# A change to a kernel

A Trainium2 kernel in Tile. Each change is traced through the code before it is run; then its result is given, and at the end why.

## The inputs

From the reference program:

~~~python
D_MODEL = 1024
BATCH = 1
SEQ = 512
DEPTH = 1
CHUNK = 64
EPS = 1e-6
NEG_INF = -1e30
ATT_HEADS = 8
ATT_HEAD_DIM = 64
ATT_WIDTH = ATT_HEADS * ATT_HEAD_DIM
LEFT_CHUNKS = 8
BAND_CHUNKS = LEFT_CHUNKS + 1
BAND = BAND_CHUNKS * CHUNK
REL_MAX = 128
REL_BUCKETS = (CHUNK - 1) + REL_MAX + 1
SSM_WIDTH = D_MODEL - ATT_WIDTH
SSM_GROUP = 16
SSM_GROUPS = SSM_WIDTH // SSM_GROUP
SSM_STATE = 64
MIX_WIDTH = ATT_WIDTH + SSM_WIDTH
IN_WIDTH = 3 * ATT_WIDTH + SSM_WIDTH
MEM_LEN = 256
MEM_HEADS = 4
MEM_HEAD_DIM = D_MODEL // MEM_HEADS
PEER_HEADS = 8
PEER_KEYS = 128
PEER_EXPERTS = PEER_KEYS * PEER_KEYS
PEER_TOPK = 16
PEER_QDIM = 256
PEER_BLOCK = 128
kernel_name = 'hybrid_chunkattn_s5_peer_block'
~~~

The reference program's inputs, by name, type and shape:

~~~text
x: float32 [1, 512, 1024]
mem: float32 [1, 256, 1024]
norm_mix_g: float32 [1, 1024]
w_in: float32 [1, 1024, 2048]
att_q_g: float32 [1, 64]
att_k_g: float32 [1, 64]
rel_bias: float32 [1, 8, 192]
ssm_lam_re: float32 [1, 32, 64]
ssm_lam_im: float32 [1, 32, 64]
ssm_log_step: float32 [1, 32]
ssm_b_re: float32 [1, 32, 64, 16]
ssm_b_im: float32 [1, 32, 64, 16]
ssm_c_re: float32 [1, 32, 16, 64]
ssm_c_im: float32 [1, 32, 16, 64]
ssm_d: float32 [1, 32, 16]
ssm_w_glu: float32 [1, 512, 512]
ssm_b_glu: float32 [1, 512]
att_out_g: float32 [1, 512]
ssm_out_g: float32 [1, 512]
w_out: float32 [1, 1024, 1024]
norm_mem_g: float32 [1, 1024]
norm_memkv_g: float32 [1, 1024]
w_mem_q: float32 [1, 1024, 1024]
w_mem_k: float32 [1, 1024, 1024]
w_mem_v: float32 [1, 1024, 1024]
mem_q_g: float32 [1, 256]
mem_k_g: float32 [1, 256]
w_mem_o: float32 [1, 1024, 1024]
norm_peer_g: float32 [1, 1024]
w_peer_q: float32 [1, 1024, 2048]
peer_keys: float32 [1, 8, 2, 128, 128]
peer_u: float32 [1, 16384, 1024]
peer_v: float32 [1, 16384, 1024]
~~~

## The kernel

This version passes the check below. Parts that the changes do not touch are left out, as marked.

~~~python
from contextlib import ExitStack
import numpy as np
import concourse.bass as bass
import concourse.tile as tile
from concourse import mybir
from concourse.masks import make_identity
F32 = mybir.dt.float32
F32R = mybir.dt.float32r
BF16 = mybir.dt.bfloat16
FP16 = mybir.dt.float16
I32 = mybir.dt.int32
U32 = mybir.dt.uint32
AF = mybir.ActivationFunctionType
OP = mybir.AluOpType
AX = mybir.AxisListType
PSUM = bass.MemoryType.PSUM
DRAM = bass.MemoryType.DRAM
EPS = 1e-6
NEG = -1e30
NEG_BIG = -3.0e38
TWO_PI = 6.283185307179586
C1 = 6.28125
C2 = 0.0019350051879882812
C3 = TWO_PI - C1 - C2
MAGIC = 12582912.0
VEC = {}
_o = 0
for _n, _w in (("gatt", 4), ("gssm", 4), ("bglu", 4), ("gmq", 2), ("gmk", 2), ("gaq", 1), ("gak", 1),
               ("lstep", 16), ("lre", 16), ("lim", 16)):
    VEC[_n] = (_o, _w)
    _o += _w
NVEC = _o
NB8 = 10
PLAN = 'im012kK34g5v6V7'
POG = 0
LK = "v"
LV = "gv"
LO = "gv"
LM = "g"
LG = "v"
LQ = "g"
NSB = 3
NPT = 3
QT = 'ggaaagga'
NT_ = "s"
OT = "ss"
BANKS = {"g": 2, "s": 2, "a": 4}
class Ctx:
    pass
def setup(tc, es):
    c = Ctx()
    c.alt = 0
    c.nc = nc = tc.nc
    c.V, c.S, c.G, c.P = nc.vector, nc.scalar, nc.gpsimd, nc.tensor
    pool = lambda n, **k: es.enter_context(tc.tile_pool(name=n, **k))
    c.cp, c.ps, c.wp, c.tp, c.dr = (pool("cp", bufs=1), pool("ps", bufs=1, space=PSUM), pool("wp", bufs=1),
                                    pool("tmp", bufs=2), pool("dr", bufs=1, space=DRAM))
    V, S, G, P = c.V, c.S, c.G, c.P
    c.ident = c.cp.tile([128, 128], F32, name="ident")
    make_identity(nc, c.ident)
    c.eps = c.cp.tile([128, 1], F32, name="eps")
    G.memset(c.eps, EPS)
    c.ones = c.cp.tile([128, 2], F32, name="ones")
    G.memset(c.ones, 1.0)
    c.mhalf = c.cp.tile([128, 4], F32, name="mhalf")
    G.memset(c.mhalf, -0.5)
    c.X0 = c.cp.tile([128, 1024], F32, name="X0")
    c.h2 = c.dr.tile([4, 128, 1024], F32, name="h2")
    def pst(tag, name):
        return c.ps.tile([128, 512], F32, tag="ps" + tag, name=name, bufs=BANKS[tag])
    def t2(name, w=512, dt=F32):
        return c.tp.tile([128, w], dt, tag="t2", name=name, bufs=6)
    def t4(name, dt=F32, w=1024):
        return c.tp.tile([128, w], dt, tag="t4", name=name, bufs=4)
    def small(name, shape, dt=F32, bufs=4):
        return c.tp.tile(shape, dt, tag=name, name=name, bufs=bufs)
    def p8(shape, name, dt):
        return c.cp.tile(shape, dt, tag="p8", name=name, bufs=4)
    def vc(name, i=None):
        o, w = VEC[name]
        return c.vec[:, o:o + w] if i is None else c.vec[:, o + i:o + i + 1]
    def load_split(src, leng=None):
        if isinstance(leng, str):
            c.alt += 1
            leng = None if leng[c.alt % len(leng)] == "v" else G
        sh = list(src.shape)
        raw = c.wp.tile(sh, F32, tag="wraw", name="wraw", bufs=3)
        nc.sync.dma_start(raw, src)
        hi = c.wp.tile(sh, F32R, tag="whi", name="whi", bufs=4)
        lo = c.wp.tile(sh, F32R, tag="wlo", name="wlo", bufs=4)
        S.activation(hi, raw, AF.Copy)
        leng = leng or V
        ins = leng.tensor_tensor(lo, raw, hi, op=OP.subtract).ins
        if leng is G:
            c.lo_ins = ins
        c.split_ins = ins
        return hi, lo
    def rpow(dst, src, scale):
        n = src.shape[1]
        v = small("rv", [128, 4])
        V.tensor_scalar(v[:, :n], src, scale, EPS, op0=OP.mult, op1=OP.add)
        G.tensor_tensor(dst, v[:, :n], c.mhalf[:, :n], op=OP.pow)
    def mm3(out, lhs, rhs, first, last):
        P.matmul(out, lhs[0], rhs[0], start=first, stop=False)
        P.matmul(out, lhs[0], rhs[1], start=False, stop=False)
        P.matmul(out, lhs[1], rhs[0], start=False, stop=last)
    def gemmT(out, src, XT, leng=None):
        w = load_split(src, leng)
        for k in range(8):
            mm3(out, [t[:, k] for t in w], [t(k) for t in XT], k == 0, k == 7)
    def gemmT2(outs, srcs, XT, halves, leng=None):
        ws = [load_split(s, leng) for s in srcs]
        for h in halves:
            t_ = slice(h * 256, h * 256 + 256)
            for out, w in zip(outs, ws):
                for k in range(8):
                    mm3(out[:, t_], [t[:, k] for t in w], [t(k)[:, t_] for t in XT], k == 0, k == 7)
    def gemmN(srcs, XT, blocks, evac, k0=0, leng=None):
        ws = [[load_split(s, leng or G) for s in col] for col in srcs]
        for b in blocks:
            for ct, col in enumerate(ws):
                pv = pst("g", "pv")
                nk = 2 * len(col)
                for k in range(nk):
                    mm3(pv, [t(k0 + k)[:, b * 128:(b + 1) * 128] for t in XT], [t[:, k % 2] for t in col[k // 2]],
                        k == 0, k == nk - 1)
                evac(b, ct, pv)
    def gemmK(srcs, XT, blocks, evac, tag="g", leng=None):
        pvs = [pst(tag, "pv") for _ in blocks]
        for i, s in enumerate(srcs):
            w = load_split(s, leng or G)
            for b, pv in zip(blocks, pvs):
                for k in range(2):
                    mm3(pv, [t(2 * i + k)[:, b * 128:(b + 1) * 128] for t in XT], [t[:, k] for t in w],
                        i == 0 and k == 0, i == len(srcs) - 1 and k == 1)
        for b, pv in zip(blocks, pvs):
            evac(b, 0, pv)
    def norm_T(src, blocks, gain, hl, keep=None, gb=None):
        if gb is None:
            gb = t4("gb")
            nc.sync.dma_start(gb, gain.partition_broadcast(128))
        for b in blocks:
            xn = t4("xn")
            ss = small("nss", [128, 2])
            S.activation(xn, src(b), AF.Square, accum_out=ss[:, 0:1])
            rpow(ss[:, 1:2], ss[:, 0:1], 1.0 / 1024)
            V.scalar_tensor_tensor(xn, src(b), ss[:, 1:2], gb, op0=OP.mult, op1=OP.mult)
            if keep:
                keep(b, xn)
            for half in range(2):
                pt = pst("s", "ntp")
                for q in range(4):
                    k = half * 4 + q
                    P.transpose(pt[:, q * 128:(q + 1) * 128], xn[:, k * 128:(k + 1) * 128], c.ident)
                pt3 = pt.rearrange("p (k t) -> p k t", k=4)
                hi, lo = hl[0].part(half, b), hl[1].part(half, b)
                S.activation(hi, pt3, AF.Copy)
                c.nt_ins = V.tensor_tensor(lo, pt3, hi, op=OP.subtract).ins
    for f in (pst, t2, t4, small, p8, vc, load_split, rpow, mm3, gemmT, gemmT2, gemmN, gemmK, norm_T):
        setattr(c, f.__name__, f)
    return c
class Rows:
    def __init__(self, make, name, w=512):
        self.make, self.name, self.w, self.n, self.tl = make, name, w, 2048 // w, {}
    def tile(self, i):
        if i not in self.tl:
            self.tl[i] = self.make([128, self.n, self.w], f"{self.name}{i}", F32R)
        return self.tl[i]
    def __call__(self, k):
        return self.tile(k // self.n)[:, k % self.n]
    def part(self, half, b):
        k = half * 4
        return self.tile(k // self.n)[:, k % self.n:k % self.n + 4, b * 128:(b + 1) * 128]
def pair(make, name, w=512):
    return Rows(make, name + "h", w), Rows(make, name + "l", w)
def front(tc, I, c):
    nc, V, S, G, P, cp, tp = c.nc, c.V, c.S, c.G, c.P, c.cp, c.tp
    pst, t2, t4, small, vc, rpow, mm3, gemmT, gemmN, norm_T = (
        c.pst, c.t2, c.t4, c.small, c.vc, c.rpow, c.mm3, c.gemmT, c.gemmN, c.norm_T)
    ident, ones, load_split = c.ident, c.ones, c.load_split
    with tc.tile_pool(name="f1", bufs=1) as f1:
        def b8(shape, name, dt=F32):
            return f1.tile(shape, dt, tag="b8", name=name, bufs=NB8)
        def fx(name, shape, dt=F32):
            return f1.tile(shape, dt, name=name)
        c.vec = fx("vec", [128, NVEC])
        xr = I["x"].rearrange("(b p) d -> b p d", p=128)
        def load_x(h, gb=None):
            for b in range(4):
                nc.sync.dma_start(h[b // 2][:, b % 2], xr[b])
                if b == 0 and gb is not None:
                    nc.sync.dma_start(gb, I["gmix"].partition_broadcast(128))
            return lambda b: h[b // 2][:, b % 2]
        gb = b8([128, 1024], "gb")
        h = [b8([128, 2, 1024], f"h{i}") for i in range(2)]
        x = load_x(h, gb)
        tab = b8([128, 8, 256], "tab")
        s5 = tab[:, 0:4].rearrange("p a (g c) -> p a g c", g=16)
        Bb = tab[:, 4:6].rearrange("p a (g c) -> p a g c", g=16)
        nci = tab[:, 6].rearrange("p (g c) -> p g c", g=16)
        AR = tab[:, 7, 0:128].rearrange("p (a g j) -> p a g j", a=2, g=16)
        XT = pair(c.p8, "XT")
        norm_T(x, range(4), None, XT, gb=gb)
        Us = c.dr.tile([4, 512, 128], F32, name="Us")
        Ug = b8([128, 16, 128], "Ug")
        pus = [pst("g", "pu") for _ in range(2)]
        c.gemmT2(pus, [I["w_u"][m] for m in range(2)], XT, (0, 1), G)
# ... lines 208 to 211 left out
        for m in range(4):
            if m < 2:
                pu = pus[m]
            else:
                pu = pst("g", "pu")
                gemmT(pu, I["w_u"][m], XT, V)
            uT = t2("uT").rearrange("p (j c) -> p j c", j=4)
            S.activation(uT, pu.rearrange("p (c j) -> p j c", j=4), AF.Copy)
            nc.sync.dma_start(Us[:, m * 128:(m + 1) * 128, :].rearrange("j p c -> p j c"), uT)
        for a in range(2):
# ... lines 222 to 227 left out
        T = G.tensor_tensor
        def cmul(T, or_, oi, ar, ai, br, bi, t0, t1):
            T(t0, ar, br, op=OP.mult)
            T(t1, ai, bi, op=OP.mult)
            T(or_, t0, t1, op=OP.subtract)
            T(t0, ar, bi, op=OP.mult)
            T(t1, ai, br, op=OP.mult)
            T(oi, t0, t1, op=OP.add)
        step, th, mg, n_, r_, den = sc[0], sc[1], sc[2], sc[3], sc[4], sc[5]
        lr, li = vc("lre"), vc("lim")
        S.activation(step, vc("lstep"), AF.Exp)
        V.tensor_tensor(th, li, step, op=OP.mult)
        V.tensor_tensor(mg, lr, step, op=OP.mult)
# ... lines 241 to 255 left out
        V.tensor_tensor(a_r, mg, rho_r, op=OP.mult)
        V.tensor_tensor(a_i, mg, rho_i, op=OP.mult)
        zr = n_
        V.tensor_scalar(zr, a_r, 1.0, None, op0=OP.subtract)
        V.tensor_tensor(den, lr, lr, op=OP.mult)
        V.tensor_tensor(r_, li, li, op=OP.mult)
        V.tensor_tensor(den, den, r_, op=OP.add)
        V.reciprocal(den, den)
        t0, t1 = sc[6], sc[7]
        V.tensor_tensor(t0, zr, lr, op=OP.mult)
        V.tensor_tensor(t1, a_i, li, op=OP.mult)
        V.tensor_tensor(t0, t0, t1, op=OP.add)
        V.tensor_tensor(fr, t0, den, op=OP.mult)
        V.tensor_tensor(t0, a_i, lr, op=OP.mult)
        V.tensor_tensor(t1, zr, li, op=OP.mult)
        V.tensor_tensor(t0, t0, t1, op=OP.subtract)
        V.tensor_tensor(fi, t0, den, op=OP.mult)
        sm0, sm1 = [tab[:, 7, o:o + 64].rearrange("p (g j) -> p g j", g=16) for o in (128, 192)]
        for p_ in (1, 2):
            sh = [128, 16, p_]
            cmul(V.tensor_tensor, AP_r[:, :, p_ + 1:2 * p_ + 1], AP_i[:, :, p_ + 1:2 * p_ + 1],
                 AP_r[:, :, 1:1 + p_], AP_i[:, :, 1:1 + p_],
                 AP_r[:, :, p_:p_ + 1].broadcast_to(sh), AP_i[:, :, p_:p_ + 1].broadcast_to(sh),
                 sm0[:, :, :p_], sm1[:, :, :p_])
        V.tensor_tensor(mag4, mg, mg, op=OP.mult)
        V.tensor_tensor(mag4, mag4, mag4, op=OP.mult)
        u0, u1 = [t4(n)[:, :256].rearrange("p (g c) -> p g c", g=16) for n in ("u0", "u1")]
        cmul(T, Bb[:, 0], Bb[:, 1], fr.unsqueeze(2).broadcast_to([128, 16, 16]),
             fi.unsqueeze(2).broadcast_to([128, 16, 16]), s5[:, 0], s5[:, 1], u0, u1)
        BB = c.X0.rearrange("p (a g c) -> p a g c", a=2, g=16)
        G.memset(BB, 0.0)
        for g in range(2):
            G.tensor_copy(BB[64 * g:64 * g + 64, :, :, 16 * g:16 * g + 16], Bb[64 * g:64 * g + 64])
        G.tensor_scalar(nci, s5[:, 3], -1.0, None, op0=OP.mult)
        CAr, CAi = b8([128, 16, 128], "CAr"), b8([128, 16, 128], "CAi")
        sh4 = [128, 16, 4, 16]
        def diag(T, dst, x, y, op):
            for a in range(2):
                r = slice(64 * a, 64 * a + 64)
                G.memset(dst[r, :, 64 * (1 - a):64 * (1 - a) + 64], 0.0)
                T(dst[r, :, r].rearrange("p g (j c) -> p g j c", j=4), x[r], y[r], op=op)
        def w4(n, g=16):
            return t4(n)[:, :g * 64].rearrange("p (g j c) -> p g j c", g=g, j=4)
        cr, ci = [v.unsqueeze(2).broadcast_to(sh4) for v in (s5[:, 2], nci)]
        pr, pi = [v[:, :, 0:4].unsqueeze(3).broadcast_to(sh4) for v in (AP_r, AP_i)]
        w0, w1 = w4("w0"), w4("w1")
        V.tensor_tensor(w0, cr, pr, op=OP.mult)
        V.tensor_tensor(w1, ci, pi, op=OP.mult)
        diag(V.tensor_tensor, CAr, w0, w1, OP.add)
        w0, w1 = w4("w0"), w4("w1")
        V.tensor_tensor(w0, cr, pi, op=OP.mult)
        V.tensor_tensor(w1, ci, pr, op=OP.mult)
# ... lines 308 to 315 left out
        def square_unit():
            V.tensor_tensor(s0, r4[:, 0], r4[:, 0], op=OP.mult)
            V.tensor_tensor(s1, r4[:, 1], r4[:, 1], op=OP.mult)
            V.tensor_tensor(nr, r4[:, 0], r4[:, 1], op=OP.mult)
            V.tensor_tensor(r4[:, 0], s0, s1, op=OP.subtract)
            V.tensor_scalar(r4[:, 1], nr, 2.0, None, op0=OP.mult)
            V.tensor_tensor(s0, r4[:, 0], r4[:, 0], op=OP.mult)
            V.tensor_tensor(s1, r4[:, 1], r4[:, 1], op=OP.mult)
            V.tensor_tensor(s0, s0, s1, op=OP.add)
            V.tensor_scalar(s0, s0, -0.5, 1.5, op0=OP.mult, op1=OP.add)
            V.tensor_tensor(r4[:, 0], r4[:, 0], s0, op=OP.mult)
            V.tensor_tensor(r4[:, 1], r4[:, 1], s0, op=OP.mult)
        for _ in range(2):
            square_unit()
        Tr, Ti = b8([128, 16, 128], "Tr"), b8([128, 16, 128], "Ti")
        V.memset(Tr[:, :, 0:1], 1.0)
        V.memset(Ti[:, :, 0:1], 0.0)
        n = 1
        while n < 128:
            tt0, tt1 = [t4(n__)[:, :16 * n].rearrange("p (g c) -> p g c", g=16) for n__ in ("tt0", "tt1")]
            sh = [128, 16, n]
            cmul(V.tensor_tensor, Tr[:, :, n:2 * n], Ti[:, :, n:2 * n], Tr[:, :, 0:n], Ti[:, :, 0:n],
                 r4[:, 0].unsqueeze(2).broadcast_to(sh), r4[:, 1].unsqueeze(2).broadcast_to(sh), tt0, tt1)
            if n < 64:
                square_unit()
            n *= 2
        def make_Mn(hf):
            s_ = slice(hf * 8, hf * 8 + 8)
            T = V.tensor_tensor if hf == 0 else G.tensor_tensor
            sh = [128, 8, 4, 16]
            w2 = lambda n: t2(n).rearrange("p (g j c) -> p g j c", g=8, j=4)
            m_ = [t4(f"Mn{hf}").rearrange("p (g n) -> p g n", g=8) for _ in range(2)]
            br, bi = [Bb[:, h, s_].unsqueeze(2).broadcast_to(sh) for h in range(2)]
            ar, ai = [AR[:, h, s_].unsqueeze(3).broadcast_to(sh) for h in range(2)]
            w0, w1 = w2("w0"), w2("w1")
            T(w0, br, ar, op=OP.mult)
# ... lines 352 to 356 left out
            diag(T, m_[1], w0, w1, OP.add)
            return m_
        Mn = make_Mn(0)
        id2 = fx("id2", [32, 2, 16])
        nc.sync.dma_start(id2, I["id2"])
        Kc = b8([32, 16, 128], "Kc")
        Mx = b8([128, 16, 128], "Mx")
        def local():
            G.memset(Mx, 0.0)
            dd = t4("dd")[:32, :512].rearrange("p (g a c) -> p g a c", g=16, a=2)
            shd = [32, 16, 2, 16]
            G.tensor_tensor(dd, id2.unsqueeze(1).broadcast_to(shd),
                            dsk.unsqueeze(2).unsqueeze(3).broadcast_to(shd), op=OP.mult)
            for q in range(4):
                pt = pst("a", "kps")
                for z in range(4):
                    o = pt[:32, z * 128:(z + 1) * 128]
                    P.matmul(o, BB[:, 0, q * 4 + z], CAr[:, q * 4 + z], start=True, stop=False)
                    P.matmul(o, BB[:, 1, q * 4 + z], CAi[:, q * 4 + z], start=False, stop=True)
                S.activation(Kc[:, q * 4:q * 4 + 4].rearrange("p a b -> p (a b)"), pt[:32, :], AF.Copy)
            k0 = Kc.rearrange("p g (a j c) -> p g a j c", a=2, j=4)[:, :, :, 0]
            V.tensor_tensor(k0, k0, dd, op=OP.add)
            for a in range(2):
                for j in range(4):
                    r = 64 * a + 16 * j
                    (nc.sync if j % 2 else nc.scalar).dma_start(
                        Mx[r:r + 16, :, r:64 * a + 64], Kc[16 * a:16 * a + 16, :, 64 * a:64 * a + 64 - 16 * j])
        def min_T(hf, Mn):
            m_ = [t4("MT").rearrange("p (g n) -> p g n", g=8) for _ in range(2)]
            for h in range(2):
                for q in range(2):
                    pt = pst("a", "mtp")
                    for z in range(4):
                        P.transpose(pt[:, z * 128:(z + 1) * 128],
                                    Mn[h][:, q * 4 + z], ident)
                    S.activation(m_[h][:, q * 4:q * 4 + 4].rearrange("p a b -> p (a b)"), pt, AF.Copy)
            return m_
        XX = []
        def a2(name):
            return f1.tile([128, 512], F32, tag="asb", name=name, bufs=NSB)
        def p2(name):
            return f1.tile([128, 512], F32, tag="apt", name=name, bufs=NPT)
        def scan(q, MT):
            pb = [pst("s", "pb") for _ in range(2)]
            s_ = slice(q * 4, q * 4 + 4)
            v3 = lambda a: a.rearrange("p (g c) -> p g c", g=4)
            for h in range(2):
                for z in range(4):
                    P.matmul(pb[h][:, z * 128:(z + 1) * 128], MT[h][:, q % 2 * 4 + z], Ug[:, q * 4 + z], start=True, stop=True)
            X = t4("XX").rearrange("p (h g c) -> p h g c", h=2, g=4)
            XX.append(X)
            G.memset(X[:, :, :, 0:1], 0.0)
            br, bi = v3(pb[0]), v3(pb[1])
            tr, ti = Tr[:, s_], Ti[:, s_]
            x0, x1, zr_, zi_ = [v3(f(n_)) for n_, f in (("x0", p2), ("x1", p2), ("zr", a2), ("zi", a2))]
            V.tensor_tensor(x0, br, tr, op=OP.mult)
            V.tensor_tensor(x1, bi, ti, op=OP.mult)
            V.tensor_tensor(zr_, x0, x1, op=OP.add)
            V.tensor_tensor(x0, bi, tr, op=OP.mult)
            V.tensor_tensor(x1, br, ti, op=OP.mult)
            V.tensor_tensor(zi_, x0, x1, op=OP.subtract)
            for z in (zr_, zi_):
                for g in range(4):
                    V.tensor_tensor_scan(z[:, g], mag4[:, q * 4 + g:q * 4 + g + 1].broadcast_to([128, 128]), z[:, g], 0.0,
                                         op0=OP.mult, op1=OP.add)
            n_ = slice(0, 127)
            T = V.tensor_tensor
            T(x0, zr_, tr, op=OP.mult)
            T(x1, zi_, ti, op=OP.mult)
            T(X[:, 0, :, 1:128], x0[:, :, n_], x1[:, :, n_], op=OP.subtract)
            T(x0, zr_, ti, op=OP.mult)
            T(x1, zi_, tr, op=OP.mult)
            T(X[:, 1, :, 1:128], x0[:, :, n_], x1[:, :, n_], op=OP.add)
        def readout(q):
            py = pst("s", "py")
            for z in range(4):
                g = q * 4 + z
                X = XX[q]
                o = py[:, z * 128:(z + 1) * 128]
                P.matmul(o, Mx[:, g], Ug[:, g], start=True, stop=False)
                P.matmul(o, CAr[:, g], X[:, 0, z], start=False, stop=False)
                P.matmul(o, CAi[:, g], X[:, 1, z], start=False, stop=True)
            S.activation(Ug[:, q * 4:q * 4 + 4].rearrange("p g c -> p (g c)"), py, AF.Copy)
        yT = []
        def relay():
            Ys = c.dr.tile([32, 16, 4, 128], F32, name="Ys")
            for a in range(2):
                for j in range(4):
                    (nc.sync if j % 2 else nc.scalar).dma_start(
                        Ys.rearrange("(g a) ch j c -> a j ch g c", a=2)[a, j], Ug[64 * a + 16 * j:64 * a + 16 * j + 16])
            yT.append(b8([128, 4, 512], "yT"))
            nc.scalar.dma_start(yT[0], Ys.rearrange("(m g) ch j c -> (g ch) m (j c)", m=4))
        qk = [b8([128, 4, 512], n_) for n_ in ("qT", "kT")]
        gq8 = fx("gq8", [128, 1])
        V.tensor_scalar(gq8, vc("gaq", 0), 0.125, None, op0=OP.mult)
        ind = fx("ind", [128, 4, 8])
        nc.sync.dma_start(ind, I["ind"])
        sel, selr = t2("sel")[:8], f1.tile([8, 512], F32R, tag="bt", name="selr", bufs=2)
        nc.sync.dma_start(sel, I["sel"])
        V.tensor_copy(selr, sel)
        pns = []
        for i in range(2):
            pn = pst("a", "pn")
            for m in range(4):
                pq = pst("g", "pq")
                gemmT(pq, I["w_qk"][i * 4 + m], XT, V)
                sq = t2("sq")
                S.activation(sq, pq, AF.Square)
                S.activation(qk[i][:, m], pq, AF.Copy, scale=vc("gak", 0) if i else gq8)
                P.matmul(pn[:8], ind[:, m], sq, start=m == 0, stop=m == 3)
            pns.append(pn)
            if i == 0:
                local()
                MT = min_T(0, Mn)
                scan(0, MT)
            else:
                scan(1, MT)
                Mn = make_Mn(1)
                readout(0)
                readout(1)
                MT = min_T(1, Mn)
                scan(2, MT)
        rhl = []
        for pn in pns:
            vr, rs, nw = [t2(n_)[:8] for n_ in ("vr", "rs", "nw")]
            V.tensor_scalar(vr, pn[:8], 1.0 / 64, EPS, op0=OP.mult, op1=OP.add)
            S.activation(rs, vr, AF.Ln)
            S.activation(rs, rs, AF.Exp, scale=-0.5)
            V.tensor_tensor(nw, rs, rs, op=OP.mult)
            V.tensor_tensor(nw, nw, vr, op=OP.mult)
            V.tensor_scalar(nw, nw, -0.5, 1.5, op0=OP.mult, op1=OP.add)
            V.tensor_tensor(rs, rs, nw, op=OP.mult)
            rh, rl = t2("rh", 512, F32R)[:8], t2("rl", 512, F32R)[:8]
            V.tensor_copy(rh, rs)
            V.tensor_tensor(rl, rs, rh, op=OP.subtract)
            rhl.append((rh, rl))
        vN = b8([128, 4, 512], "vN")
        gemmN([[I["w_v"][i] for i in range(4)]], XT, range(4), lambda b, ct, p: S.activation(vN[:, b], p, AF.Copy), leng=V)
        scan(3, MT)
        readout(2)
        readout(3)
        relay()
        for i, (rh, rl) in enumerate(rhl):
            for m in range(4):
                pbc = pst("a", "pbc")
                P.matmul(pbc, selr[:, m * 128:(m + 1) * 128], rh, start=True, stop=False)
                P.matmul(pbc, selr[:, m * 128:(m + 1) * 128], rl, start=False, stop=True)
                V.tensor_tensor(qk[i][:, m], qk[i][:, m], pbc, op=OP.mult)
        M = []
        def mem_in():
            M.extend(pair(c.p8, "M", 256))
            me = c.p8([128, 2, 1024], "me", F32)
            nc.scalar.dma_start(me, I["mem"].rearrange("(b p) d -> p b d", p=128))
            norm_T(lambda b: me[:, b], range(2), I["gkv"], M)
        mkv = {}
        def mem_k(ct):
            if ct == 0:
                mkv["kN"] = b8([128, 2, 1024], "kN")
                mkv["ks"] = small("ks", [128, 2, 4], bufs=1)
            kN, ks = mkv["kN"], mkv["ks"]
            def ev(b, _, p):
                S.activation(kN[:, b, ct * 512:(ct + 1) * 512], p, AF.Copy)
                for e in range(2):
                    S.activation(t2("kj")[:, :256], p[:, e * 256:(e + 1) * 256], AF.Square,
                                 accum_out=ks[:, b, ct * 2 + e:ct * 2 + e + 1])
            c.gemmK([I["w_mk"][ct * 4 + i] for i in range(4)], M, range(2), ev, leng=LK)
            if ct == 0:
                return
            mkT = mkv["k"] = b8([128, 8, 256], "mkT")
            dg = []
            for b in range(2):
                rk = small("rk", [128, 4])
                rpow(rk, ks[:, b], 1.0 / 256)
                d_ = t2("dg").rearrange("p (h t) -> p h t", h=4)
                V.tensor_tensor(d_, ident.unsqueeze(1).broadcast_to([128, 4, 128]),
                                rk.unsqueeze(2).broadcast_to([128, 4, 128]), op=OP.mult)
                dg.append(d_)
            for hd in range(4):
                pk = pst("g", "pk")
                for m in range(2):
                    for b in range(2):
                        P.matmul(pk[:, m * 256 + b * 128:m * 256 + (b + 1) * 128], kN[:, b, hd * 256 + m * 128:hd * 256 + (m + 1) * 128],
                                 dg[b][:, hd], start=True, stop=True)
                for m in range(2):
                    S.activation(mkT[:, hd * 2 + m], pk[:, m * 256:(m + 1) * 256], AF.Copy, scale=vc("gmk", m))
        def mem_v(ct):
            if ct == 0:
                mkv["v"] = b8([128, 2, 1024], "mv")
            c.gemmK([I["w_mv"][ct * 4 + i] for i in range(4)], M, range(2),
                  lambda b, _, p: S.activation(mkv["v"][:, b, ct * 512:(ct + 1) * 512], p, AF.Copy), leng=LV)
        mix = pair(c.p8, "mix")
        rst = fx("rst", [128, 2, 4])
        def glu_in():
            yT.extend(b8([128, 4, 512], n, F32R) for n in ("yh", "yl"))
            S.activation(yT[0], yT[0], AF.Gelu)
            for m in range(4):
                S.activation(yT[1][:, m], yT[0][:, m], AF.Copy)
                V.tensor_tensor(yT[2][:, m], yT[0][:, m], yT[1][:, m], op=OP.subtract)
        def glu():
            yh, yl = yT[1:]
            sqs = t2("sqs")
            sg = [v.rearrange("p (m t) -> p m t", m=2) for v in (c.X0, t4("sg"))]
            for m in range(4):
                pz = pst("g", "pz")
                wg = load_split(I["w_glu"][m], LG)
                for k in range(4):
                    mm3(pz, [t[:, k] for t in wg], [yh[:, k], yl[:, k]], k == 0, k == 3)
                V.tensor_scalar(sg[m // 2][:, m % 2], pz, vc("bglu", m), None, op0=OP.add)
            for s_ in sg:
                S.activation(s_, s_, AF.Sigmoid)
            for m in range(4):
                ssm = t2("ssm")
                V.tensor_tensor(ssm.rearrange("p (c j) -> p j c", j=4), sg[m // 2][:, m % 2].rearrange("p (j c) -> p j c", j=4),
                                yT[0][:, m].rearrange("p (j c) -> p j c", j=4), op=OP.mult)
                sq = t2("sq2") if m else sqs
                S.activation(sq, ssm, AF.Square)
                if m:
                    G.tensor_tensor(sqs, sqs, sq, op=OP.add)
                S.activation(mix[0](4 + m), ssm, AF.Copy, scale=vc("gssm", m))
                V.scalar_tensor_tensor(mix[1](4 + m), ssm, vc("gssm", m), mix[0](4 + m), op0=OP.mult, op1=OP.subtract)
            pss = pst("s", "pss")
            for b in range(4):
                P.matmul(pss[:, b * 2:b * 2 + 2], sqs[:, b * 128:(b + 1) * 128], ones[:, 0:2], start=True, stop=True)
            rpow(rst[:, 1], pss[:, 0:8].rearrange("p (b t) -> p b t", t=2)[:, :, 0], 1.0 / 512)
        att = b8([128, 4, 512], "att")
        def att_head(h):
            qT, kT = qk
            r_ = slice((h % 2) * 64, (h % 2) * 64 + 64)
            bt = f1.tile([128, 512], F32, tag="bt", name="bt", bufs=2)
            nc.sync.dma_start(bt, I["bt"][h])
            G.memset(bt[0:64, 448:512], NEG)
            po = pst("g" if h < POG else "s", "po")
            sm = small("asm", [128, 2, 4])
            for grp in ((3,), (2,), (0, 1)):
                pS = pst("a", "pS")
                sb = a2("asb")
                pt = p2("apt")
                o = 0
                for b in grp:
                    n = 128 * (b + 1)
                    P.matmul(pS[:, o:o + n], qT[r_, h // 2, b * 128:(b + 1) * 128], kT[r_, h // 2, :n], start=True, stop=True)
                    V.tensor_tensor_reduce(sb[:, o:o + n], pS[:, o:o + n], bt[:, 512 - n:512], -1.0, -NEG_BIG, OP.add, OP.min, sm[:, 0, b:b + 1])
                    c.exp_ins = S.activation(sb[:, o:o + n], sb[:, o:o + n], AF.Exp, bias=sm[:, 0, b:b + 1], scale=-1.0, accum_out=sm[:, 1, b:b + 1]).ins
                    o += n
                for kb in range(o // 128):
                    P.transpose(pS[:, kb * 128:(kb + 1) * 128], sb[:, kb * 128:(kb + 1) * 128], ident)
                V.tensor_copy(pt[:, :o], pS[:, :o])
                o = 0
                for b in grp:
                    for kb in range(b + 1):
                        P.matmul(po[:, b * 64:(b + 1) * 64], pt[:, o:o + 128], vN[:, kb, h * 64:(h + 1) * 64],
                                 start=kb == 0, stop=kb == b)
                        o += 128
            V.reciprocal(sm[:, 1], sm[:, 1])
            V.tensor_tensor(att[:, :, h * 64:(h + 1) * 64], po[:, :256].rearrange("p (b d) -> p b d", b=4),
                            sm[:, 1].unsqueeze(2).broadcast_to([128, 4, 64]), op=OP.mult)
        todo = {"m": mem_in, "i": glu_in, "g": glu, "k": lambda: mem_k(0), "K": lambda: mem_k(1), "v": lambda: mem_v(0), "V": lambda: mem_v(1)}
        for o in PLAN:
            att_head(int(o)) if o.isdigit() else todo[o]()
        sums = small("sums", [128, 4])
        for b in range(4):
            junk = t2("aj")
            S.activation(junk, att[:, b], AF.Square, accum_out=sums[:, b:b + 1])
            pT = pst("s", "paT")
            for k in range(4):
                P.transpose(pT[:, k * 128:(k + 1) * 128], att[:, b, k * 128:(k + 1) * 128], ident)
            for k in range(4):
                s_ = pT[:, k * 128:(k + 1) * 128]
                d_ = slice(b * 128, (b + 1) * 128)
                S.activation(mix[0](k)[:, d_], s_, AF.Copy, scale=vc("gatt", k))
                V.scalar_tensor_tensor(mix[1](k)[:, d_], s_, vc("gatt", k), mix[0](k)[:, d_], op0=OP.mult, op1=OP.subtract)
        rpow(rst[:, 0], sums, 1.0 / 512)
        x = load_x([b8([128, 2, 1024], f"h{i}") for i in range(2)])
        for part in (1, 0):
            def add(b, ct, p):
                o = x(b)[:, ct * 512:(ct + 1) * 512]
                V.scalar_tensor_tensor(o, p, rst[:, part, b:b + 1], o, op0=OP.mult, op1=OP.add)
            gemmN([[I["w_out"][ct * 4 + part * 2 + i] for i in range(2)] for ct in range(2)], mix, range(4), add, k0=part * 4, leng=LO)
        H = pair(c.p8, "H")
        norm_T(x, range(4), I["gmem"], H)
        mkT, mv = mkv["k"], mkv["v"]
        O = pair(b8, "O")
        def mem_head(hd):
            mq = t4("mq").rearrange("p (m t) -> p m t", m=2)
            pn = pst(NT_, "pmn")
            pqs = [pst(QT[hd * 2 + m], "pmq") for m in range(2)]
            if hd == 0:
                c.gemmT2(pqs, [I["w_mq"][m] for m in range(2)], H, (0, 1), LQ)
            sqs = [t2("sqm") for _ in range(2)]
            for m in range(2):
                pq = pqs[m]
                if hd:
                    gemmT(pq, I["w_mq"][hd * 2 + m], H, LQ)
                S.activation(sqs[m], pq, AF.Square)
                V.tensor_scalar(mq[:, m], pq, vc("gmq", m), None, op0=OP.mult)
            sq = sqs[0]
            V.tensor_tensor(sq, sq, sqs[1], op=OP.add)
            for b in range(4):
                P.matmul(pn[:, b * 2:b * 2 + 2], sq[:, b * 128:(b + 1) * 128], ones[:, 0:2], start=True, stop=True)
            rq = small("rq", [128, 4])
            rpow(rq, pn[:, 0:8].rearrange("p (b t) -> p b t", t=2)[:, :, 0], 1.0 / 256)
            V.tensor_scalar(rq, rq, 0.0625, None, op0=OP.mult)
            yield
            pTs = t4("pTs").rearrange("p (m t) -> p m t", m=2)
            pTp = [pst("a", "pmT") for _ in range(2)]
            sm = small("msm", [128, 2, 4])
            for b in range(4):
                pS = pst("a", "pmS")
                for m in range(2):
                    P.matmul(pS[:, :256], mq[:, m, b * 128:(b + 1) * 128], mkT[:, hd * 2 + m], start=m == 0, stop=m == 1)
                mx, se = sm[:, 0, b:b + 1], sm[:, 1, b:b + 1]
                V.reduce_max(mx, pS[:, :256], axis=AX.X)
                V.scalar_tensor_tensor(mx, mx, -1.0, rq[:, b:b + 1], op0=OP.mult, op1=OP.mult)
                pe = t2("mpe")[:, :256]
                S.activation(pe, pS[:, :256], AF.Exp, bias=mx, scale=rq[:, b:b + 1], accum_out=se)
                V.reciprocal(se, se)
                V.tensor_scalar(pe, pe, se, None, op0=OP.mult)
                for m in range(2):
                    P.transpose(pTp[m][:, b * 128:(b + 1) * 128], pe[:, m * 128:(m + 1) * 128], ident)
            for m in range(2):
                V.tensor_copy(pTs[:, m], pTp[m])
            for m in range(2):
                po = pst(OT[m], "pmo")
                for kb in range(2):
                    P.matmul(po, mv[:, kb, hd * 256 + m * 128:hd * 256 + (m + 1) * 128], pTs[:, kb], start=kb == 0, stop=kb == 1)
                S.activation(O[0](hd * 2 + m), po, AF.Copy)
                V.tensor_tensor(O[1](hd * 2 + m), po, O[0](hd * 2 + m), op=OP.subtract)
        hs = [mem_head(hd) for hd in range(4)]
        next(hs[0])
        for hd in range(4):
            if hd < 3:
                next(hs[hd + 1])
            for _ in hs[hd]:
                pass
        order = (2, 3, 1, 0)
        for part in range(2):
            def add(b, ct, p):
                o = x(b)[:, ct * 512:(ct + 1) * 512]
                V.tensor_tensor(o, p, o, op=OP.add)
            gemmN([[I["w_mo"][ct * 4 + part * 2 + i] for i in range(2)] for ct in range(2)], O, order, add, k0=part * 4, leng=LM)
        def keep0(b, xn):
            nc.scalar.dma_start(c.h2[b], x(b))
            if b == 0:
                V.tensor_copy(c.X0, xn)
        c.PT = pair(c.p8, "PT")
        norm_T(x, order, I["gpeer"], c.PT, keep0)
NT = 384
LEAD = 28
NSPILL = 8
FREE = 12
HOLD = 10
IOH = 2
ULV = (8,)
KS = 2
H0 = 2
SLACK = 4
WTP = 1
LATE = (6, 18, 30)
PREP = (1, 3)
GSC = 32768.0
ROWS = ((0, 1, 16), (1, 1, 8), (2, 2, 5), (4, 4, 3), (8, 8, 1))
NC_ = sum(n * w for _, n, w in ROWS)
IOX = bass.IndirectOffsetOnAxis
def peer(tc, I, c, out):
    nc, V, S, G, P = c.nc, c.V, c.S, c.G, c.P
    pst, t2, t4, mm3, ident, load_split, h2 = c.pst, c.t2, c.t4, c.mm3, c.ident, c.load_split, c.h2
    PTh, PTl = c.PT
    with tc.tile_pool(name="pp", bufs=1) as pp, tc.tile_pool(name="tq", bufs=2) as tq:
        def s8(shape, name):
            return pp.tile(shape, F32, tag="s8", name=name, bufs=4)
        def act_tile(name):
            return pp.tile([128, NT], F32, tag="act", name=name, bufs=LEAD + 3)
        keys = s8([128, 16, 128], "keys")
        nc.scalar.dma_start(keys, I["keys"])
        iob = pp.tile([128, NC_, 16], BF16, name="iob")
        ioz = pp.tile([128, 128, 2], FP16, name="ioz")
        def iota(t, n, w):
            with tc.issue_after(c.lo_ins):
                G.iota(t, pattern=[[1, n], [0, w]], base=0, channel_multiplier=0, allow_small_or_imprecise_dtypes=True)
        ORDER = (1, 2, 3, 0)
        top, ex = [pp.tile([128, 4, 8, 16], F32, name=n) for n in ("top", "ex")]
        gt = top
        gs = pp.tile([128, 4, 8], F32, name="gs")
        ei = pp.tile([128, 128], I32, name="ei")
        late = {}
        S0 = c.dr.tile([6, 128, NT], F32, name="S0")
        def queries(h):
            early = t2("sc").rearrange("p (s b n) -> p s b n", s=2, b=2)
            pqs = [pst("g", "ppq") for _ in range(2)]
            if h == 0:
                c.gemmT2(pqs, [I["w_pq"][i] for i in range(2)], c.PT, (1, 0), G)
            for s in range(2):
                hs = h * 2 + s
                pq = pqs[s]
                if h:
                    c.gemmT(pq, I["w_pq"][hs], c.PT, G)
                qT = t2("pqT")
                S.activation(qT, pq, AF.Copy)
                pS = pst("a", "ppS").rearrange("p (b n) -> p b n", b=4)
                for i, b in enumerate(ORDER):
                    P.matmul(pS[:, i], qT[:, b * 128:(b + 1) * 128], keys[:, hs], start=True, stop=True)
                S.activation(early[:, s], pS[:, 0:2], AF.Copy)
                r = slice(hs % 3 * 128, hs % 3 * 128 + 128)
                for i in range(2):
# ... lines 761 to 768 left out
        def topk(h, scs, g):
            nb, b0 = len(scs[0]), (0, 2, 3)[g]
            tv = tq.tile([128, 2, nb, 16], F32, tag="tv", name="tv")
            ti = tq.tile([128, 2, nb, 16], U32, tag="ti", name="ti")
# ... lines 773 to 780 left out
            tf = tq.tile([128, 2, nb, 16], F32, tag="tf", name="tf")
            S.activation(tf[:, 0], ti[:, 0], AF.Copy, scale=128.0)
            S.activation(tf[:, 1], ti[:, 1], AF.Copy)
            ca = tq.tile([128, nb, NC_], F32, tag="ca", name="ca")
            cx = tq.tile([128, nb, NC_], F32, tag="cx", name="cx")
# ... lines 786 to 794 left out
            pi = tq.tile([128, nb, 16], U32, tag="pi", name="pi")
            pf = tq.tile([128, nb, 16], BF16, tag="pf", name="pf")
# ... lines 797 to 804 left out
            for b in range(nb):
                sh = [128, NC_, 16]
                eq = tq.tile(sh, BF16, tag="eq", name="eq")
                ev = pp.tile([128, 16, NC_], F32, tag="ev", name="ev", bufs=1)
# ... lines 809 to 811 left out
        def gates(g):
            r = ((0, 2), (2, 3), (3, 4))[g]
            r = slice(*r)
            gt_, gs_ = gt[:, r], gs[:, r]
            V.tensor_copy(gs_, gt_[:, :, :, 0])
            V.tensor_tensor(gt_, gt_, gs_.unsqueeze(3).broadcast_to(gt_.shape), op=OP.subtract)
            S.activation(gt_, gt_, AF.Exp)
            V.tensor_reduce(gs_, gt_, axis=AX.X, op=OP.add)
            V.reciprocal(gs_, gs_)
            V.tensor_tensor(gt_, gt_, gs_.unsqueeze(3).broadcast_to(gt_.shape), op=OP.mult)
            if g == 2:
                V.tensor_copy(ei, ex[:, 3].rearrange("p h k -> p (h k)"))
        def topk_late(h, g):
            if g == 2:
                for hs in (h * 2, h * 2 + 1):
                    if hs % 3 == 0:
                        late[1] = act_tile("sc0")
                        n = min(16 - hs, 3) * 128
                        nc.sync.dma_start(late[1][:, :n], S0[hs // 3, :, :n])
                    late[h, hs % 2, 1] = late[1][:, hs % 3 * 128:hs % 3 * 128 + 128]
            topk(h, [[late[h, s, g - 1]] for s in range(2)], g)
# ... lines 833 to 842 left out
        dots = pp.tile([128, 128], F32, name="dots")
# ... lines 844 to 861 left out
        Wd = c.dr.tile([32, 128, 12, 4, 32], F32, name="Wd")
        prepared = {}
        def prepare(b):
# ... lines 865 to 874 left out
            iT = tq.tile([128, 64, 2, 2], FP16, tag="iT", name="iT")
            V.tensor_copy(iT.rearrange("p q a z -> p a q z"), pt[:, 0:256].rearrange("p (a q z) -> p a q z", a=2, z=2))
            gp = [tq.tile([128, 128], FP16, tag=f"gp{i}", name=f"gp{i}") for i in range(2)]
# ... lines 878 to 880 left out
        def build_w():
            for b in range(3):
                sh = [128, 4, 128, 2]
                for sb in range(4):
# ... lines 885 to 888 left out
                    for q in range(4):
                        AE = t4("oAE", FP16, 2048).rearrange("p (x i z) -> p x i z", x=8, z=2)
                        AE4 = AE.rearrange("p (q a) i z -> p q a i z", a=2)
                        A, E = AE4[:, :, 1], AE4[:, :, 0]
                        B = [t2(n, 1024, FP16).rearrange("p (q i z) -> p q i z", q=4, z=2) for n in ("oB0", "oB1")]
# ... lines 894 to 916 left out
        UORDER = [*range(128 - NSPILL, 128), *range(128 - NSPILL)]
        Ad = c.dr.tile([NSPILL, 128, NT], F32, name="Ad")
# ... lines 919 to 933 left out
        def u_phase(n):
            for _ in u_steps(n):
                pass
        acc = []
        def load_wt(i):
            wts[i] = wt = s8([128, 12, 128], "wt")
            nc.scalar.dma_start(wt, Wd[i].rearrange("i s c t -> i s (c t)"))
# ... lines 941 to 985 left out
        for _ in gw:
# ... lines 987 to 1009 left out
        for _ in gg:
# ... lines 1011 to 1017 left out
    def c(a):
        return np.ascontiguousarray(a)
    def wT(w):
        k = w.shape[0] // 128
        return c(w.reshape(k, 128, w.shape[1] // 128, 128).transpose(2, 1, 0, 3))
    def wN(w):
        return c(w.reshape(w.shape[0] // 256, 2, 128, w.shape[1] // 512, 512).transpose(3, 0, 2, 1, 4)
                 .reshape(-1, 128, 2, 512))
    def col(v):
        return v.reshape(-1, 128).T
# ... lines 1028 to 1037 left out
    ct = lambda v: b5(v.transpose(0, 2, 1))
# ... lines 1039 to 1041 left out
    bt = i["rel_bias"][0][:, bucket]
# ... lines 1043 to 1056 left out
def body(tc, I, out):
    I["pv"] = I["peer_v"].rearrange("(c i) d -> c i d", c=128)
    with ExitStack() as es:
        c = setup(tc, es)
        front(tc, I, c)
        peer(tc, I, c, out)
def kernel(**inputs):
# ... lines 1064 to 1066 left out
    arrays, I = {}, {}
    for name, a in lay(inputs).items():
        arrays[f"in_{name}_dram"] = a
        I[name] = nc.dram_tensor(f"in_{name}_dram", a.shape, mybir.dt.from_np(a.dtype), kind="ExternalInput").ap()
    out = nc.dram_tensor("out_0_dram", (512, 1024), F32, kind="ExternalOutput").ap()
# ... lines 1072 to 1076 left out
~~~

## The check

Each version is built for the chip and then run in the instruction-level simulator with its race detector on. The run must end, and the outputs must be finite and agree with the reference within bounds. A version can fail by a data race, a semaphore race, a deadlock, NaN or inf, wrong values, a read of memory that it has not written, or a refusal by the build. The simulator fills memory that was never written with NaN and refuses most reads of bytes that still belong to an earlier tile. Tile gives a tile its slot at its first write; tiles of one tag take their slots in the order in which the code first writes them, while other ready work may be reordered; a deadlock over slots is found when the kernel is built. The race detector takes semaphore waits and drains, with what follows from them, as order. Queue order serves between TensorE's matmuls and transposes, except in the row-tile case below; on another engine it does not order a compute instruction's write after an earlier compute instruction's read, whatever the distance. It also counts as data races, when nothing orders them, two engines on one PSUM bank and 32-partition quadrant, reads included; two matmuls from different row tiles of one tiling mode into one bank and quadrant; and two Pool instructions in which different Q7 cores both read or both write the same 16 partitions, the cores being counted from each operand's start partition. A wait on an engine's compute instruction covers its earlier compute instructions. Most reads of SBUF or PSUM bytes last written under another tensor's name are refused, padding included.

## Change 1, to the kernel above

~~~diff
--- before.py
+++ after.py
@@ -31,7 +31,7 @@
     _o += _w
 NVEC = _o
 NB8 = 10
-PLAN = 'im012kK34g5v6V7'
+PLAN = 'i012K34g5v6V7'
 POG = 0
 LK = "v"
 LV = "gv"
@@ -446,6 +446,48 @@
                         Ys.rearrange("(g a) ch j c -> a j ch g c", a=2)[a, j], Ug[64 * a + 16 * j:64 * a + 16 * j + 16])
             yT.append(b8([128, 4, 512], "yT"))
             nc.scalar.dma_start(yT[0], Ys.rearrange("(m g) ch j c -> (g ch) m (j c)", m=4))
+        M = []
+        def mem_in():
+            M.extend(pair(b8, "M", 256))
+            me = b8([128, 2, 1024], "me")
+            nc.scalar.dma_start(me, I["mem"].rearrange("(b p) d -> p b d", p=128))
+            norm_T(lambda b: me[:, b], range(2), I["gkv"], M)
+        mkv = {}
+        def mem_k(ct):
+            if ct == 0:
+                mkv["kN"] = c.p8([128, 2, 1024], "kN", F32)
+                mkv["ks"] = small("ks", [128, 2, 4], bufs=1)
+            kN, ks = mkv["kN"], mkv["ks"]
+            def ev(b, _, p):
+                S.activation(kN[:, b, ct * 512:(ct + 1) * 512], p, AF.Copy)
+                for e in range(2):
+                    S.activation(t2("kj")[:, :256], p[:, e * 256:(e + 1) * 256], AF.Square,
+                                 accum_out=ks[:, b, ct * 2 + e:ct * 2 + e + 1])
+            c.gemmK([I["w_mk"][ct * 4 + i] for i in range(4)], M, range(2), ev, leng=LK)
+            if ct == 0:
+                return
+            mkT = mkv["k"] = b8([128, 8, 256], "mkT")
+            dg = []
+            for b in range(2):
+                rk = small("rk", [128, 4])
+                rpow(rk, ks[:, b], 1.0 / 256)
+                d_ = t2("dg").rearrange("p (h t) -> p h t", h=4)
+                V.tensor_tensor(d_, ident.unsqueeze(1).broadcast_to([128, 4, 128]),
+                                rk.unsqueeze(2).broadcast_to([128, 4, 128]), op=OP.mult)
+                dg.append(d_)
+            for hd in range(4):
+                pk = pst("g", "pk")
+                for m in range(2):
+                    for b in range(2):
+                        P.matmul(pk[:, m * 256 + b * 128:m * 256 + (b + 1) * 128], kN[:, b, hd * 256 + m * 128:hd * 256 + (m + 1) * 128],
+                                 dg[b][:, hd], start=True, stop=True)
+                for m in range(2):
+                    S.activation(mkT[:, hd * 2 + m], pk[:, m * 256:(m + 1) * 256], AF.Copy, scale=vc("gmk", m))
+        def mem_v(ct):
+            if ct == 0:
+                mkv["v"] = b8([128, 2, 1024], "mv")
+            c.gemmK([I["w_mv"][ct * 4 + i] for i in range(4)], M, range(2),
+                  lambda b, _, p: S.activation(mkv["v"][:, b, ct * 512:(ct + 1) * 512], p, AF.Copy), leng=LV)
         qk = [b8([128, 4, 512], n_) for n_ in ("qT", "kT")]
         gq8 = fx("gq8", [128, 1])
         V.tensor_scalar(gq8, vc("gaq", 0), 0.125, None, op0=OP.mult)
@@ -455,6 +497,7 @@
         nc.sync.dma_start(sel, I["sel"])
         V.tensor_copy(selr, sel)
         pns = []
+        mem_in()
         for i in range(2):
             pn = pst("a", "pn")
             for m in range(4):
@@ -492,6 +535,7 @@
             rhl.append((rh, rl))
         vN = b8([128, 4, 512], "vN")
         gemmN([[I["w_v"][i] for i in range(4)]], XT, range(4), lambda b, ct, p: S.activation(vN[:, b], p, AF.Copy), leng=V)
+        mem_k(0)
         scan(3, MT)
         readout(2)
         readout(3)
@@ -502,48 +546,6 @@
                 P.matmul(pbc, selr[:, m * 128:(m + 1) * 128], rh, start=True, stop=False)
                 P.matmul(pbc, selr[:, m * 128:(m + 1) * 128], rl, start=False, stop=True)
                 V.tensor_tensor(qk[i][:, m], qk[i][:, m], pbc, op=OP.mult)
-        M = []
-        def mem_in():
-            M.extend(pair(c.p8, "M", 256))
-            me = c.p8([128, 2, 1024], "me", F32)
-            nc.scalar.dma_start(me, I["mem"].rearrange("(b p) d -> p b d", p=128))
-            norm_T(lambda b: me[:, b], range(2), I["gkv"], M)
-        mkv = {}
-        def mem_k(ct):
-            if ct == 0:
-                mkv["kN"] = b8([128, 2, 1024], "kN")
-                mkv["ks"] = small("ks", [128, 2, 4], bufs=1)
-            kN, ks = mkv["kN"], mkv["ks"]
-            def ev(b, _, p):
-                S.activation(kN[:, b, ct * 512:(ct + 1) * 512], p, AF.Copy)
-                for e in range(2):
-                    S.activation(t2("kj")[:, :256], p[:, e * 256:(e + 1) * 256], AF.Square,
-                                 accum_out=ks[:, b, ct * 2 + e:ct * 2 + e + 1])
-            c.gemmK([I["w_mk"][ct * 4 + i] for i in range(4)], M, range(2), ev, leng=LK)
-            if ct == 0:
-                return
-            mkT = mkv["k"] = b8([128, 8, 256], "mkT")
-            dg = []
-            for b in range(2):
-                rk = small("rk", [128, 4])
-                rpow(rk, ks[:, b], 1.0 / 256)
-                d_ = t2("dg").rearrange("p (h t) -> p h t", h=4)
-                V.tensor_tensor(d_, ident.unsqueeze(1).broadcast_to([128, 4, 128]),
-                                rk.unsqueeze(2).broadcast_to([128, 4, 128]), op=OP.mult)
-                dg.append(d_)
-            for hd in range(4):
-                pk = pst("g", "pk")
-                for m in range(2):
-                    for b in range(2):
-                        P.matmul(pk[:, m * 256 + b * 128:m * 256 + (b + 1) * 128], kN[:, b, hd * 256 + m * 128:hd * 256 + (m + 1) * 128],
-                                 dg[b][:, hd], start=True, stop=True)
-                for m in range(2):
-                    S.activation(mkT[:, hd * 2 + m], pk[:, m * 256:(m + 1) * 256], AF.Copy, scale=vc("gmk", m))
-        def mem_v(ct):
-            if ct == 0:
-                mkv["v"] = b8([128, 2, 1024], "mv")
-            c.gemmK([I["w_mv"][ct * 4 + i] for i in range(4)], M, range(2),
-                  lambda b, _, p: S.activation(mkv["v"][:, b, ct * 512:(ct + 1) * 512], p, AF.Copy), leng=LV)
         mix = pair(c.p8, "mix")
         rst = fx("rst", [128, 2, 4])
         def glu_in():
~~~

### Trace

1. Hunks in order.
- `PLAN` becomes `'i012K34g5v6V7'`, dropping `m` and `k`.
- `mem_in`, `mem_k` and `mem_v` move above the q/k section. M (two tiles) and `me` go from tag `p8` to tag `b8`, and `kN` goes from `b8` to `p8`.
- `mem_in()` is now called before the `for i in range(2)` loop: tags b8, t4, nss and rv, PSUM tag `pss`.
- `mem_k(0)` is called after the `vN` gemm: tags wraw/whi/wlo, t2, p8 and ks, PSUM `psg`.
- The old definitions go.

2. Names. `mem_in` uses `I["mem"]`, `I["gkv"]`, `norm_T`, `pair` and `b8`, all bound earlier. `pair(b8, "M", 256)` calls `make([128, 8, 256], name, F32R)`, and `b8(shape, name, dt=F32)` accepts that. `me` takes the F32 default. Each tile is 8 KiB per partition, the size of the other b8 tiles, so no pool grows.

3. p8 with four slots. XT fills all four: `pair(c.p8, "XT")` with w=512 makes two hi and two lo tiles. `kN` is first written in `mem_k(0)`, after the `vN` gemm, XT's last reader, so a slot can free by then. The first `mix` tiles are written in `glu`, after `K`, which is kN's last reader. Four slots suffice, and this closes.

4. b8 with ten slots: who is alive when the q/k loop begins? `gb`, `h0` and `h1` end with the first `norm_T`. `tab` holds s5, Bb, nci and AR; `make_Mn(1)` reads Bb and AR, in trip i=1. Ug, CAr and CAi are read by `readout(3)`, and Ug by `relay`. Tr and Ti are read by `scan(3)`. That is six: tab, Ug, CAr, CAi, Tr, Ti.

5. `mem_in()` now adds `me`, Mh and Ml, making nine. `me` ends with its own norm, leaving eight. Mh and Ml are read by `mem_k(0)`, `mem_k(1)`, `mem_v(0)` and `mem_v(1)`, so they last until `V` in PLAN.

6. Trip i=0. `S.activation(qk[i][:, m], pq, ...)` first writes qT: nine. Then `local()` runs `G.memset(Mx, 0.0)`: ten. Then `S.activation(Kc[:, q * 4:q * 4 + 4]...)` needs an eleventh slot. Before the change the same point had tab, Ug, CAr, CAi, Tr, Ti, qT and Mx, so Kc was ninth and kT tenth; the count fitted exactly.

7. Can any of the ten be released without Kc? Mx is filled from Kc by the DMAs and read by `readout`. Ug, CAr and CAi wait for the readouts, which read Mx. qT waits for attention, which also needs kT and vN, both later in b8 order. Tr and Ti wait for `scan(3)`, which needs the second `min_T` and so `make_Mn(1)`. M waits for `mem_v(1)`; its `mv`, and `mkT` too, are later b8 tiles. Only tab remains.

8. Could `make_Mn(1)` run ahead on Pool and free tab? Its reads of Bb and AR go into t2 tiles (`w2`), and t2 tiles are first written in code order, so all four `sq` of trip i=1 must come first. For m=0 and m=1, `pq` takes the two `psg` banks (`BANKS["g"]` is 2). Each bank is read by `S.activation(qk[1][:, m], pq, ...)`, which first writes kT. kT follows Kc in b8 order, so it has no slot and neither bank is released. For m=2 `pq` finds no bank, `sq` is never written, and the t2 tiles of `make_Mn(1)` never get their turn. tab stays held.

9. A second lock points the same way. `dd` (t4, four slots) is read by `V.tensor_tensor(k0, k0, dd, ...)`, which needs Kc. XX0 waits for `readout(0)`, and XX1 for `readout(1)`. That leaves one t4 slot, while `make_Mn(1)` writes two tiles.

10. Do left-out lines matter? The omitted part of `make_Mn` only adds uses. The omitted setup lines could add holders, not shorten the printed lifetimes. An unseen line cannot remove the cycle.

11. Remaining places: PSUM `pss` in the moved norm has two rotating banks with no older holder, and `mem_k(0)` reads M after `mem_in` writes it. Both are sound. The first fault is the b8 cycle: Kc waits for a slot whose holders wait on Kc or kT. It does not depend on timing, and slot deadlocks are found at build, so the forecast is a deadlock.

Verdict before the run: it deadlocks (chance of passing: 4 in 100).

### Result

The version deadlocked.

~~~text
DeadlockException: Deadlock detected!
Tile bt_1671 (needed by I-1672, InstDMACopy from kernel.py::588) is waiting for a slot of tag 'bt' (without tag= or offset=, a tile's tag is its name) of pool 'f1' (bufs=2); all of that tag's slots are held by bt_1620, selr_666.
Tile kps_891 (needed by I-892, InstMatmult from kernel.py::374) is waiting for a slot of tag 'psa' of pool 'ps' (bufs=4); all of that tag's slots are held by kps_861, kps_871, kps_881, pn_717.
Tile Kc_657 (needed by I-870, InstActivation from kernel.py::376) is waiting for a slot of tag 'b8' of pool 'f1' (bufs=10); all of that tag's slots are held by CAi_461, CAr_460, Mh0_685, Ml0_686, Mx_658, Ti_512, Tr_511, Ug_184, qT_659, tab_94.
Tile pq_1043 (needed by I-1050, InstMatmult from kernel.py::104) is waiting for a slot of tag 'psg' of pool 'ps' (bufs=2); all of that tag's slots are held by pq_1008, pq_973.
Tile whi_1300 (needed by I-1302, InstActivation from kernel.py::91) is waiting for a slot of tag 'whi' (without tag= or offset=, a tile's tag is its name) of pool 'wp' (bufs=4); all of that tag's slots are held by whi_1046, whi_1081, whi_1288, whi_1294.
Tile wraw_1436 (needed by I-1437, InstDMACopy from kernel.py::88) is waiting for a slot of tag 'wraw' (without tag= or offset=, a tile's tag is its name) of pool 'wp' (bufs=3); all of that tag's slots are held by wraw_1298, wraw_1304, wraw_1418.
If the tiles on a line above must be live at the same time, raise bufs= for their tag or give some of them another tag.
  line 1074, in kernel: with tile.TileContext(nc, schedule_with_timeline_sim=True) as tc:
~~~

## Trying a fix

Step 6 found it: Kc_657 is the eleventh `b8` claimant, and Mh0_685 and Ml0_686 are the two extra holders among ten. The psg line, pq_1043 behind pq_1008 and pq_973, is step 8's. M needs slots outside `b8`, available once XT dies after the `vN` gemm.

~~~diff
--- before.py
+++ after.py
@@ -449,8 +449,10 @@
         M = []
         def mem_in():
-            M.extend(pair(b8, "M", 256))
-            me = b8([128, 2, 1024], "me")
+            M.extend(pair(c.p8, "M", 256))
+            me = c.p8([128, 2, 1024], "me", F32)
             nc.scalar.dma_start(me, I["mem"].rearrange("(b p) d -> p b d", p=128))
-            norm_T(lambda b: me[:, b], range(2), I["gkv"], M)
+            mgb = c.p8([128, 1024], "mgb", F32)
+            nc.sync.dma_start(mgb, I["gkv"].partition_broadcast(128))
+            norm_T(lambda b: me[:, b], range(2), None, M, gb=mgb)
         mkv = {}
         def mem_k(ct):
@@ -498,5 +500,4 @@
         V.tensor_copy(selr, sel)
         pns = []
-        mem_in()
         for i in range(2):
             pn = pst("a", "pn")
@@ -536,4 +537,5 @@
         vN = b8([128, 4, 512], "vN")
         gemmN([[I["w_v"][i] for i in range(4)]], XT, range(4), lambda b, ct, p: S.activation(vN[:, b], p, AF.Copy), leng=V)
+        mem_in()
         mem_k(0)
         scan(3, MT)
~~~

The loop's `b8` count returns to ten, and XT's four p8 slots serve me, mgb, Mh and Ml, then kN; kN ends at `K`, before mix. Two MT tiles and XX2 hold three t4 slots, so xn rotates through the last one, which is why the gain sits in p8. Four t2 slots hold rh and rl, leaving two for kj. No pool grows. The remaining risk is a hidden t4 or PSUM cycle before `scan(3, MT)`. Chance of passing: 85 in 100.

The patched version passed the check.

The run confirms that M, `me` and the gain fit in `p8` after the `vN` gemm, and that no hidden t4 or PSUM cycle remained; the patched version was not run on a chip. The patch cures the fault. It gives up the `mem_in()` call before the q/k loop, but keeps `mem_in()` and `mem_k(0)` before `scan(3, MT)`. Moving the gain to `p8` was not tested alone.

## Why change 1 failed

The deciding rule comes from the check's description: a tile gets its slot at its first write, and the tiles of one tag are first written in code order. The code gives the count and the message confirms it. In the first kernel, M in `p8` and `mem_in` called only from PLAN left Kc ninth and kT tenth of the ten `b8` slots.

On a chip. The build stops while the instructions are being ordered, so no program exists and nothing reaches a chip.

The trace in hindsight. The forecast was right. Steps 4 to 6 decided it, and step 8 is borne out by the two `psg` holders.

Step 9 is false in counting XX0 and XX1 among the t4 holders: at the stall neither has been written. `mtp` follows the blocked kps_891 in `psa`, so `min_T(0)` and `scan(0)` cannot begin. The t4 holders are likely two Mn(0) tiles and dd, which also leave one slot; no t4 line is printed. The trace missed the `psa` lock. Step 2's "the size of the other b8 tiles" is false for `gb`, a `[128, 1024]` tile of 4 KiB; a slot takes the largest tile of its tag, so its conclusion that no pool grows still holds.

Step 10 rightly set the left-out lines aside. Step 9's dd reader also stands in the patched version, where Kc gets its slot.

To carry over. When a long-lived tile moves to another tag or is first written earlier, list that tag's holders at each later first write until its last reader. Where all slots are held, check that some holder can be released without the waiting tile and without any tile that must be written after it in the same tag.
